# A change to a kernel

A Trainium2 kernel in Tile. Each change is traced through the code before it is run; then its result is given, and at the end why.

## The inputs

From the reference program:

~~~python
D_MODEL = 1024
BATCH = 1
SEQ = 2048
DEPTH = 1
HG_HEADS = 4
HG_KDIM = 128
HG_VDIM = 128
HG_WIDTH = HG_HEADS * HG_KDIM
CHUNK = 32
LRU_WIDTH = 512
LRU_BLOCKS = 8
LRU_BLOCK_DIM = LRU_WIDTH // LRU_BLOCKS
CONV_WIDTH = 4
LRU_C = 8.0
D_MIX = HG_WIDTH + LRU_WIDTH
D_IN = 4 * HG_WIDTH + 2 * LRU_WIDTH
D_FF = -(-8 * D_MODEL // (3 * 256)) * 256
EPS = 1e-6
kernel_name = 'hybrid_hgrn2_rglru_parallel_heads'
_drawn_inputs = setup_inputs
def setup_inputs(seed: int = 0) -> dict:
    key = jax.random.key(seed)
    ks = jax.random.split(key, 20)
    f32 = jnp.float32
    nrm = lambda k, shape, scale: (jax.random.normal(k, shape, f32) * scale)
    s_lru = jax.random.uniform(ks[12], (DEPTH, LRU_WIDTH), f32, 0.9, 0.999) ** (1.0 / LRU_C)
    return {
        'x': nrm(ks[0], (BATCH, SEQ, D_MODEL), 1.0),
        'mix_norm_w': 1.0 + nrm(ks[1], (DEPTH, D_MODEL), 0.02),
        'w_in': nrm(ks[2], (DEPTH, D_MODEL, D_IN), D_MODEL ** -0.5),
        'hg_lb': nrm(ks[3], (DEPTH + 1, HG_WIDTH), 0.5),
        'hg_norm_w': 1.0 + nrm(ks[4], (DEPTH, HG_VDIM), 0.02),
        'conv_w': nrm(ks[5], (DEPTH, CONV_WIDTH, LRU_WIDTH), CONV_WIDTH ** -0.5),
        'conv_b': nrm(ks[6], (DEPTH, LRU_WIDTH), 0.02),
        'lru_wa': nrm(ks[7], (DEPTH, LRU_BLOCKS, LRU_BLOCK_DIM, LRU_BLOCK_DIM), LRU_BLOCK_DIM ** -0.5),
        'lru_ba': nrm(ks[8], (DEPTH, LRU_WIDTH), 0.02),
        'lru_wx': nrm(ks[9], (DEPTH, LRU_BLOCKS, LRU_BLOCK_DIM, LRU_BLOCK_DIM), LRU_BLOCK_DIM ** -0.5),
        'lru_bx': nrm(ks[10], (DEPTH, LRU_WIDTH), 0.02),
        'lru_a': jnp.log(s_lru) - jnp.log1p(-s_lru),
        'w_out': nrm(ks[11], (DEPTH, D_MIX, D_MODEL), D_MIX ** -0.5),
        'ffn_norm_w': 1.0 + nrm(ks[13], (DEPTH, D_MODEL), 0.02),
        'w_gate_up': nrm(ks[14], (DEPTH, D_MODEL, 2 * D_FF), D_MODEL ** -0.5),
        'w_down': nrm(ks[15], (DEPTH, D_FF, D_MODEL), D_FF ** -0.5),
        'final_norm_w': 1.0 + nrm(ks[16], (D_MODEL,), 0.02),
    }
def setup_inputs(seed=0):
    import zlib
    import numpy as np
    out = dict(_drawn_inputs(seed))
    spreads = {}
    factors = {'mix_norm_w': 3.557,
     'hg_norm_w': 6.789,
     'lru_ba': 29.469,
     'lru_bx': 26.912,
     'ffn_norm_w': 11.897,
     'final_norm_w': 8.159,
     'conv_b': 3.298}
    for name, (base, spread) in spreads.items():
        noise = np.random.default_rng([zlib.crc32(name.encode()), seed]).standard_normal(out[name].shape)
        drawn = base * np.exp(spread * noise) if base else spread * noise
        out[name] = __import__('jax').numpy.asarray(drawn.astype(out[name].dtype))
    for name, factor in factors.items():
        out[name] = (out[name] * factor).astype(out[name].dtype)
    return out
~~~

## The kernel

This version passes the check below. Parts that the changes do not touch are left out, as marked.

~~~python
from contextlib import ExitStack
import concourse.bass as bass
import concourse.tile as tile
from concourse import mybir
from concourse._compat import with_exitstack
from concourse.masks import make_identity
F32 = mybir.dt.float32
F32R = mybir.dt.float32r
AF = mybir.ActivationFunctionType
ALU = mybir.AluOpType
P = 128
SEQ = 2048
D = 1024
KT = D // P
HEADS = 4
NU = 4
DFF = 2816
NF = DFF // P
EPS = 1e-6
T = 1024
CW = 512
NC = T // CW
TPC = CW // P
NTT = T // P
SUB = 32
NPAIR = NF // 2
C_LB0, C_LB1, C_CONVW, C_CONVB, C_BA, C_BX, C_A, C_NW, C_HN = 0, 4, 8, 24, 28, 32, 36, 40, 48
N_COLS = 49
@with_exitstack
def hybrid_layer(ctx: ExitStack, tc: tile.TileContext, x, x_t, norm_w, cols, w_in, gate_w, w_out, w_gu, w_down, out):
    nc = tc.nc
    const = ctx.enter_context(tc.tile_pool(name="const", bufs=1))
    sb = ctx.enter_context(tc.tile_pool(name="sb", bufs=1))
    small = ctx.enter_context(tc.tile_pool(name="small", bufs=2))
    psp = ctx.enter_context(tc.tile_pool(name="ps", bufs=4, space=bass.MemoryType.PSUM))
    dram = ctx.enter_context(tc.tile_pool(name="dram", bufs=1, space=bass.MemoryType.DRAM))
    def f(t):
        return t.bitcast(F32)
    def page(nm, dt=F32):
        return sb.tile([P, CW], dt, tag="pg", name=nm, bufs=16)
    def xin(nm):
        return sb.tile([P, CW], F32, tag="xin", name=nm, bufs=4)
    def block(nm, dt=F32R):
        return sb.tile([P, 4, CW], dt, tag="bt", name=nm, bufs=14)
    def wslot(nm, shape=(P, D)):
        return sb.tile(list(shape), F32R, tag="w", name=nm, bufs=9)
    def rawt(nm, shape=(P, D)):
        return sb.tile(list(shape), F32, tag="raw", name=nm, bufs=3)
    def late(nm):
        return sb.tile([P, CW], F32, tag="late", name=nm, bufs=5)
    def bank(nm):
        return psp.tile([P, CW], F32, tag="mm", name=nm)
    def aux(nm):
        return psp.tile([P, CW], F32, tag="aux", name=nm)
    ident = const.tile([P, P], F32, name="ident")
    make_identity(nc, ident)
    mask = const.tile([P, CW], mybir.dt.bfloat16, name="mask")
# ... lines 58 to 60 left out
    for i in range(2):
        s = const.tile([P, TPC, P], F32, name=f"sct{i}")
        nc.gpsimd.memset(s, 0.0)
        sc_t.append(s)
    carry = const.tile([P, 2, HEADS, P], F32, name="carry")
    nc.gpsimd.memset(carry[:, 0], 0.0)
    hist = const.tile([P, NU, 3], F32, name="hist")
    nc.gpsimd.memset(hist, 0.0)
    hst = const.tile([P, NU], F32, name="hst")
    nc.gpsimd.memset(hst, 0.0)
    v = nc.vector
    ones = const.tile([P, 1], F32, name="ones")
    nc.gpsimd.memset(ones, 1.0)
    tinies = const.tile([P, 17, 4], F32, name="tinies")
    n4 = [0]
    def tiny():
        n4[0] += 1
        return tinies[:, n4[0] - 1, :]
    mhalf = tiny()
    nc.gpsimd.memset(mhalf, -0.5)
    par = const.tile([P, N_COLS], F32, name="par")
# ... lines 82 to 87 left out
        nc.scalar.copy(out=gwh, in_=graw)
# ... lines 89 to 119 left out
    class Stream:
        def __init__(self, specs):
            self.specs, self.made, self.next = specs, {}, 0
        def emit(self, i):
            src, nm = self.specs[i]
            raw = rawt("raw_" + nm)
            nc.sync.dma_start(out=raw, in_=src)
            hi, lo = wslot("whi_" + nm), wslot("wlo_" + nm)
            nc.scalar.copy(out=hi, in_=raw)
            v.tensor_tensor(out=lo, in0=raw, in1=f(hi), op=ALU.subtract)
            self.made[i] = (hi, lo)
        def take(self, n=1):
            res = []
            for i in range(self.next, self.next + n):
                if i not in self.made:
                    self.emit(i)
                res.append(self.made.pop(i))
            self.next += n
            return res
        def ahead(self, n):
            for i in range(self.next, min(self.next + n, len(self.specs))):
                if i not in self.made:
                    self.emit(i)
    specs = []
    for half in range(2):
# ... lines 145 to 149 left out
    ws = Stream(specs)
    def wvec(i, nm):
        t = rawt(nm)
        nc.sync.dma_start(out=t, in_=norm_w[i].partition_broadcast(P))
        return t
    def rstd_of(parts, nm):
        ss = small.tile([P, 4], F32, tag="ss", name="ss_" + nm, bufs=6)
        for i, p in enumerate(parts):
            junk = late("jk_%s_%d" % (nm, i))
            nc.scalar.activation(out=junk, in_=p, func=AF.Square, scale=1.0 / 32.0, accum_out=ss[:, i : i + 1])
        rs = ss[:, 2:3]
        v.scalar_tensor_tensor(out=rs, in0=ss[:, 0:1], scalar=EPS, in1=ss[:, 1:2], op0=ALU.add, op1=ALU.add)
        nc.gpsimd.tensor_tensor(out=rs, in0=rs, in1=mhalf[:, 0:1], op=ALU.pow)
        return rs
    def split(dst, src, scale=None):
        if scale is None:
            nc.scalar.copy(out=dst[0], in_=src)
            v.tensor_tensor(out=dst[1], in0=src, in1=f(dst[0]), op=ALU.subtract)
        else:
            nc.scalar.activation(out=dst[0], in_=src, func=AF.Copy, scale=scale)
            v.scalar_tensor_tensor(out=dst[1], in0=src, scalar=scale, in1=f(dst[0]), op0=ALU.mult, op1=ALU.subtract)
    def act_tile(nm):
        return [[block(f"{nm}_{s}{n}") for n in range(2)] for s in range(2)]
    def part(xt, s, k, ts=slice(0, CW)):
        return xt[s][k // 4][:, k % 4, ts]
    def transposed(tt, n, src, nm):
        ps = aux("tp_%s_%d" % (nm, n))
        for j in range(4):
            nc.tensor.transpose(out=ps[:, j * P : (j + 1) * P], in_=src[:, j * P : (j + 1) * P], identity=ident)
        return ps.rearrange("p (k t) -> p k t", t=P)
    def transpose_in(dst, tt, n, src, nm, scale=None):
        split([dst[s][n][:, :, tt * P : (tt + 1) * P] for s in range(2)], transposed(tt, n, src, nm), scale)
    def feat_mm(w, xt, nm):
        ps = bank(nm)
        whi, wlo = w
        for k in range(KT):
            hi, lo = part(xt, 0, k), part(xt, 1, k)
            ks = slice(k * P, (k + 1) * P)
            nc.tensor.matmul(ps, lhsT=whi[:, ks], rhs=hi, start=(k == 0), stop=False)
            nc.tensor.matmul(ps, lhsT=wlo[:, ks], rhs=hi, start=False, stop=False)
            nc.tensor.matmul(ps, lhsT=whi[:, ks], rhs=lo, start=False, stop=(k == KT - 1))
        return ps
    def tok_mm(w4, xt, tt, nm):
        ps = bank(nm)
        tsl = slice(tt * P, (tt + 1) * P)
        for k in range(KT):
            whi, wlo = w4[k // 2]
            ks = slice((k % 2) * CW, (k % 2 + 1) * CW)
            hi, lo = part(xt, 0, k, tsl), part(xt, 1, k, tsl)
            nc.tensor.matmul(ps, lhsT=hi, rhs=whi[:, ks], start=(k == 0), stop=False)
            nc.tensor.matmul(ps, lhsT=hi, rhs=wlo[:, ks], start=False, stop=False)
            nc.tensor.matmul(ps, lhsT=lo, rhs=whi[:, ks], start=False, stop=(k == KT - 1))
        return ps
    def hg_pre(h, psq, psf, nm):
# ... lines 204 to 219 left out
        def q5(t):
            return t.rearrange("p (n c h s) -> p n c h s", c=2, h=2, s=SUB)
        def ha(t):
            return t.rearrange("p (m h s) -> p m h s", h=2, s=SUB)
# ... lines 224 to 226 left out
        eB = small.tile([P, TPC, 4], F32, tag="eB", name="eB" + nm)
        v.tensor_copy(out=eB, in_=eb.rearrange("p (n j s) -> p n j s", j=4, s=SUB)[:, :, :, SUB - 1])
        G = small.tile([P, TPC, 4], F32, tag="G", name="G" + nm)
# ... lines 230 to 234 left out
        def bc(t, j, w):
            return t[:, :, j : j + 1].broadcast_to([P, TPC, w])
        QI, W = page("QI" + nm), page("W" + nm)
        qv, ev, nv, iv, wv = q5(sq), q5(eb), q5(nx), q5(QI), q5(W)
        X, Y, A, B = 0, 1, 0, 1
# ... lines 240 to 259 left out
    def hg_mid(h, c, st, vt, nm):
        hs = slice(h * P, (h + 1) * P)
# ... lines 262 to 291 left out
        S = late("S" + nm)
# ... lines 293 to 298 left out
    def hg_post(h, st, vt, nm):
        hs = slice(h * P, (h + 1) * P)
# ... lines 301 to 306 left out
        ss = small.tile([P, TPC], F32, tag="oss", name="oss" + nm)
# ... lines 308 to 316 left out
    def lru_pre(u, psx, psg, nm):
        xp = sb.tile([P, CW + 4], F32, tag="pg", name="xp" + nm, bufs=16)
        v.tensor_copy(out=xp[:, 0:3], in_=hist[:, u, :])
        nc.scalar.copy(out=xp[:, 3 : 3 + CW], in_=psx)
# ... lines 321 to 324 left out
        def cw(k):
            return par[:, C_CONVW + k * 4 + u : C_CONVW + k * 4 + u + 1]
# ... lines 327 to 334 left out
    def lru_post(u, gl, xc, xh, xl, y, nm):
        pr, pi = aux("pr" + nm), aux("pi" + nm)
        for m, pg in enumerate((pr, pi)):
# ... lines 338 to 346 left out
        nc.scalar.activation(out=r, in_=r, func=AF.Exp, scale=nmsp[:, us])
        nc.gpsimd.tensor_tensor(out=ig, in0=ig, in1=xc, op=ALU.mult)
        v.tensor_tensor(out=xc, in0=r, in1=r, op=ALU.mult)
        v.scalar_tensor_tensor(out=t, in0=xc, scalar=1.0, in1=t, op0=ALU.add, op1=ALU.mult)
        nc.scalar.activation(out=t, in_=t, func=AF.Sqrt)
        v.tensor_tensor(out=ig, in0=ig, in1=t, op=ALU.mult)
        v.tensor_tensor_scan(out=t, data0=r, data1=ig, initial=hst[:, us], op0=ALU.mult, op1=ALU.add)
        nc.gpsimd.tensor_copy(out=hst[:, us], in_=t[:, CW - 1 : CW])
        v.tensor_tensor(out=y[:, u, :], in0=t, in1=gl, op=ALU.mult)
    def norm_first():
        xn = act_tile("xn0_0")
        for tt in range(TPC):
            nm = f"x0_0_{tt}"
            xs = load_x(0, 0, tt, nm)
            if tt == 0:
                wmix = wvec(0, "wmix")
                ws.ahead(2)
            rs = rstd_of(xs, nm)
            for n in range(2):
                v.scalar_tensor_tensor(
                    out=xs[n], in0=xs[n], scalar=rs, in1=wmix[:, n * CW : (n + 1) * CW], op0=ALU.mult, op1=ALU.mult
                )
                transpose_in(xn, tt, n, xs[n], nm)
        return xn
    def load_x(half, c, tt, nm):
        r0 = half * T + c * CW + tt * P
        xs = []
        for n in range(2):
            p = xin(f"{nm}_{n}") if half == 0 and c == 0 else page(f"{nm}_{n}")
            nc.sync.dma_start(out=p, in_=x[r0 : r0 + P, n * CW : (n + 1) * CW])
            xs.append(p)
        return xs
    def norm_steps(half, c):
        o = half * T + c * CW
        box = {}
        def stat(tt):
            nm = f"x{half}_{c}_{tt}"
            if tt == 0:
                box["dg"], box["pbc"] = late(f"dg{half}_{c}"), aux(f"tpb{half}_{c}")
            dg, pbc = box["dg"], box["pbc"]
            rs = rstd_of(load_x(half, c, tt, nm), nm)
            ts = slice(tt * P, (tt + 1) * P)
            nc.gpsimd.tensor_scalar(out=dg[:, ts], in0=ident, scalar1=rs, scalar2=None, op0=ALU.mult)
            nc.tensor.matmul(pbc[:, ts], lhsT=ones.broadcast_to([P, P]), rhs=dg[:, ts], start=True, stop=True)
        def apply(k):
            if k == 0:
                box["xn"] = act_tile(f"xn{half}_{c}")
            p = xin(f"xk{half}_{c}_{k}")
            nc.sync.dma_start(out=p, in_=x_t[k * P : (k + 1) * P, o : o + CW])
            v.scalar_tensor_tensor(
                out=p, in0=p, scalar=par[:, C_NW + k : C_NW + k + 1], in1=box["pbc"], op0=ALU.mult, op1=ALU.mult
            )
            split([part(box["xn"], s, k) for s in range(2)], p)
        return box, [lambda tt=tt: stat(tt) for tt in range(TPC)], [lambda k=k: apply(k) for k in range(KT)]
    def tt_(out, a, b, op, e=None):
        (e or v).tensor_tensor(out=out, in0=a, in1=b, op=op)
    LET = dict(p1="a", p2="b", p3="c", p4="d", p5="e", p6="f", p7="g")
    ADD, SUB_, MUL = ALU.add, ALU.subtract, ALU.mult
    def acts(src, nm):
        ops = {}
        held = []
        def put(name, k, p):
            split([ops[name][s][:, k, :] for s in range(2)], p)
        pages = {}
        def load(k):
            if k == 0:
                for name in ("p1", "p5", "p6", "p7", "p2"):
                    ops[name] = [block(f"act_{LET[name]}{s}_{nm}") for s in range(2)]
            b11, b12 = (xin(f"{t}{k}_{nm}") for t in ("b11_", "b12_"))
            b21, b22 = (page(f"{t}{k}_{nm}") for t in ("b21_", "b22_"))
            for p, n, c in ((b11, 0, 0), (b12, 0, 1), (b22, 1, 1), (b21, 1, 0)):
                nc.sync.dma_start(out=p, in_=src[n][k, :, c * CW : (c + 1) * CW])
            pages[k] = b11, b12, b21, b22
        def one(k):
            b11, b12, b21, b22 = pages[k]
            put("p1", k, b11)
            tt_(b11, b12, b11, SUB_)
            put("p5", k, b11)
        def two(k):
            b11, b12, b21, b22 = pages[k]
            tt_(b11, b22, b11, SUB_)
            tt_(b12, b22, b12, SUB_, nc.gpsimd)
            put("p2", k, b21)
            put("p6", k, b11)
            tt_(b21, b21, b11, SUB_)
            put("p7", k, b12)
            held.append((b22, b21))
        def rest(i):
            name = ("p3", "p4")[i]
            ops[name] = [block(f"act_{LET[name]}{s}_{nm}") for s in range(2)]
            for k in range(4):
                put(name, k, held[k][i])
        steps = [lambda: load(0)]
        for k in range(4):
            steps.append(lambda k=k: (one(k), load(k + 1) if k < 3 else None))
            steps.append(lambda k=k: two(k))
        return ops, steps, [lambda: rest(0), lambda: rest(1)]
    ORDER = ("p1", "p5", "p6", "p7", "p2", "p3", "p4")
    class Sums:
        def __init__(self, src, nm):
            self.src, self.nm, self.op, self.raw, self.done = src, nm, {}, [None, None], set()
        def load(self, i):
            r = rawt(f"raw{i}_{self.nm}", (P, 2, CW))
            nc.sync.dma_start(out=r, in_=self.src[:, :, i * CW : (i + 1) * CW].rearrange("u p k -> p u k"))
            self.raw[i] = r
        def make(self, i):
            (a11, a21), (a12, a22) = ([r[:, u, :] for u in range(2)] if r is not None else (None, None) for r in self.raw)
            nm, name = self.nm, ORDER[i]
            if name == "p1":
                x = a11
            elif name == "p5":
                self.s1 = x = late("s1" + nm)
                tt_(x, a21, a22, ADD)
            elif name == "p6":
                self.s2 = x = late("s2" + nm)
                tt_(x, self.s1, a11, SUB_)
            elif name == "p7":
                x = late("s3" + nm)
                tt_(x, a11, a21, SUB_)
            elif name == "p2":
                x = a12
            elif name == "p3":
                x = late("s4" + nm)
                tt_(x, a12, self.s2, SUB_)
            else:
                x = a22
            w = wslot(f"wgu_{LET[name]}_{nm}", (P, 2, CW))
            split([w[:, s, :] for s in range(2)], x)
            self.op[name] = w
    def product(ps, w, b, first):
        for k in range(4):
            ks = slice(k * P, (k + 1) * P)
            hi, lo = b[0][:, k, :], b[1][:, k, :]
            for n, (s, x) in enumerate(((0, hi), (1, hi), (0, lo))):
                nc.tensor.matmul(
                    ps, lhsT=w[:, s, ks], rhs=x, start=first and k + n == 0, stop=k == 3 and n == 2, skip_group_check=not first
                )
    quads = [(half, j, m) for half in range(2) for j in range(NPAIR) for m in range(2)]
    made = {}
    def sums(q):
        if q < len(quads) and q not in made:
            half, j, m = quads[q]
            f0 = m * NF + 2 * j
            made[q] = Sums(w_gu[f0 : f0 + 2], f"{half}_{j}_{m}")
        return made.get(q)
    def sums_start(q):
        s = sums(q)
        s.load(0)
        s.load(1)
    def ffn_up(half, bops, between=()):
        between = list(between)
        q0 = half * 2 * NPAIR
        for q in range(q0, q0 + 2 * NPAIR):
            _, j, m = quads[q]
            nm = f"{half}_{j}_{m}"
            s, nxt, nn = sums(q), sums(q + 1), sums(q + 2)
            mk = bank if m == 0 else aux
            b1, b3, b2, b4 = (mk(f"quad_{i}_{nm}") for i in "aefg")
            dst = dict(p1=b1, p5=b3, p6=b2, p7=b4, p2=b1, p3=b3, p4=b4)
            end = q == q0 + 2 * NPAIR - 1 and half == 0
            for i, name in enumerate(ORDER):
                if q == q0 and i not in s.done:
                    s.make(i)
                product(dst[name], s.op.pop(name), bops[name], i < 4)
                if name == "p1":
                    e1 = page("e1" + nm)
                    nc.scalar.copy(out=e1, in_=b1)
                elif name == "p5":
                    e5 = page("e5" + nm)
                    nc.scalar.copy(out=e5, in_=b3)
                elif name == "p6":
                    u2 = page("u2" + nm)
                    tt_(u2, e1, b2, ADD)
                elif name == "p7":
                    u3 = page("u3" + nm)
                    tt_(u3, u2, b4, ADD)
                    tt_(e5, u3, e5, ADD, nc.gpsimd)
                    if m == 0:
                        nc.scalar.activation(out=e5, in_=e5, func=AF.Silu)
                        sg22 = e5
                    else:
                        tt_(e5, e5, sg22, MUL, nc.gpsimd)
                        store(half, j, 1, 1, e5)
                elif name == "p2":
                    if m == 0:
                        sg11 = page("sg11" + nm)
                        nc.scalar.activation(out=sg11, in_=b1, func=AF.Silu)
                    else:
                        tt_(sg11, sg11, b1, MUL)
                        store(half, j, 0, 0, sg11)
                elif name == "p3":
                    tt_(e1, u2, b3, ADD)
                    if m == 0:
                        nc.scalar.activation(out=e1, in_=e1, func=AF.Silu)
                        sg12 = e1
                    else:
                        tt_(e1, e1, sg12, MUL)
                        store(half, j, 0, 1, e1)
                else:
                    tt_(u2, u2, b4, ADD)
                    if m == 0:
                        nc.scalar.activation(out=u2, in_=u2, func=AF.Silu)
                        sg21 = u2
                    else:
                        tt_(u2, u2, sg21, MUL)
                        store(half, j, 1, 0, u2)
                if nxt is not None and not end:
                    nxt.make(i)
                    nxt.done.add(i)
                if between:
                    between.pop(0)()
                if nn is not None and i in (0, 4) and quads[q + 2][0] == half:
                    nn.load(i // 4)
            made.pop(q)
    def store(half, j, u, c, p):
        nc.sync.dma_start(out=a_d[half][2 * j + u][c], in_=p)
    def ffn_down(half, c, extra=()):
        extra = list(extra)
        banks = [[(bank if n == 0 else aux)(f"pd{half}_{c}_{tt}_{n}") for n in range(2)] for tt in range(TPC)]
        ops = {}
        def ready(f):
            if f >= NF or f in ops:
                return
            nm = f"d{half}_{c}_{f}"
            p = xin("a" + nm)
            nc.sync.dma_start(out=p, in_=a_d[half][f][c])
            a = wslot("a" + nm, (P, 2, CW))
            split([a[:, s, :] for s in range(2)], p)
            raw = rawt("raw_" + nm)
            nc.sync.dma_start(out=raw, in_=w_down[f])
            hi, lo = wslot("whi_" + nm), wslot("wlo_" + nm)
            split((hi, lo), raw)
            ops[f] = (a, hi, lo)
        ready(0)
        for f in range(NF):
            ready(f + 1)
            ready(f + 2)
            a, whi, wlo = ops.pop(f)
            for tt in range(TPC):
                tsl = slice(tt * P, (tt + 1) * P)
                for n in range(2):
                    ps, nsl = banks[tt][n], slice(n * CW, (n + 1) * CW)
                    nc.tensor.matmul(ps, lhsT=a[:, 0, tsl], rhs=whi[:, nsl], start=(f == 0), stop=False)
                    nc.tensor.matmul(ps, lhsT=a[:, 0, tsl], rhs=wlo[:, nsl], start=False, stop=False)
                    nc.tensor.matmul(ps, lhsT=a[:, 1, tsl], rhs=whi[:, nsl], start=False, stop=(f == NF - 1))
            if f >= 6 and extra:
                extra.pop(0)()
        for e in extra:
            e()
        wfin = wvec(2, f"wfin{half}_{c}")
        for tt in range(TPC):
            g = c * TPC + tt
            r0 = half * T + g * P
            hp = []
            for n in range(2):
                p = page(f"hd{half}_{g}_{n}")
                nc.sync.dma_start(out=p, in_=h_d[half][g][n])
                tt_(p, p, banks[tt][n], ADD)
                hp.append(p)
            rs = rstd_of(hp, f"f{half}_{g}")
            for n in range(2):
                nsl = slice(n * CW, (n + 1) * CW)
                v.scalar_tensor_tensor(out=hp[n], in0=hp[n], scalar=rs, in1=wfin[:, nsl], op0=MUL, op1=MUL)
                nc.sync.dma_start(out=out[r0 : r0 + P, nsl], in_=hp[n])
    h_d = [[[dram.tile([P, CW], F32, name=f"h{i}_{g}_{n}") for n in range(2)] for g in range(NTT)] for i in range(2)]
    hn_d = [[dram.tile([4, P, T], F32, name=f"hn{i}_{n}") for n in range(2)] for i in range(2)]
    a_d = [[[dram.tile([P, CW], F32, name=f"a{i}_{k}_{c}") for c in range(2)] for k in range(NF)] for i in range(2)]
    bops = {}
    for half in range(2):
        t0 = half * T
        if half == 0:
            xt = [norm_first()]
            ws.ahead(4)
            nb, stats, applies = norm_steps(0, 1)
            for f_ in stats:
                f_()
            later = []
            lb, omlb, nomlb, msp, nmsp, gwh, gwl = parameters()
        for c in range(NC):
            if c == 1 and half == 0:
                for f_ in applies:
                    f_()
                xt.append(nb["xn"])
            xn = xt[c]
            if c == 0:
                wv = ws.take(4)
                vts = []
            vt = block(f"v{half}_{c}", F32)
            vts.append(vt)
            for tt in range(TPC):
                ps = tok_mm(wv, xn, tt, f"pv{half}_{c}_{tt}")
                nc.scalar.copy(out=vt[:, tt, :], in_=ps)
                if later:
                    later.pop(0)()
        ys = [block(f"y{half}_{c}", F32) for c in range(NC)]
        pend = []
        def run_pending():
            for p in pend:
                p.pop(0)()
            pend[:] = [p for p in pend if p]
        for s in range(8):
# ... lines 648 to 650 left out
            ws.ahead(2)
            for c in range(NC):
                nm = f"{half}_{s}_{c}"
                pa = feat_mm(wa, xt[c], "pa" + nm)
                run_pending()
                pb = feat_mm(wb, xt[c], "pb" + nm)
                if s % 2 == 0:
                    st = hg_pre(i, pa, pb, nm)
                    nxt = [
                        lambda i=i, st=st, c=c, nm=nm: hg_mid(i, c, st, vts[c], nm),
                        lambda i=i, st=st, c=c, nm=nm: hg_post(i, st, vts[c], nm),
                    ]
                else:
                    r = lru_pre(i, pa, pb, nm)
                    nxt = [lambda i=i, r=r, c=c, nm=nm: lru_post(i, *r, ys[c], nm)]
                pend.append(nxt)
        wg = ws.take(4)
        mixes = []
        for c in range(NC):
            for tt in range(TPC):
                ps = tok_mm(wg, xt[c], tt, f"pg{half}_{c}_{tt}")
                run_pending()
                sg = page(f"sg{half}_{c}_{tt}")
                nc.scalar.activation(out=sg, in_=ps, func=AF.Silu)
                v.tensor_tensor(out=vts[c][:, tt, :], in0=vts[c][:, tt, :], in1=sg, op=ALU.mult)
            mx = act_tile(f"mx{half}_{c}")
            for tt in range(TPC):
                transpose_in(mx, tt, 0, vts[c][:, tt, :], f"o{half}_{c}_{tt}", par[:, C_HN : C_HN + 1])
            for u in range(NU):
                split([part(mx, s, 4 + u) for s in range(2)], ys[c][:, u, :])
            mixes.append(mx)
        wffn = wvec(1, f"wffn{half}")
        if half == 0:
            boxes, steps = [], [[], []]
            for c in range(NC):
                nb, stats, applies = norm_steps(1, c)
                boxes.append(nb)
                steps[c] = stats + applies
        else:
            bops[0], st, last = acts(hn_d[0], "0")
            steps = [[], st]
        hp = {}
        def norm_h(half, g, wffn, hp):
            nm = f"hs{half}_{g}"
            rs = rstd_of(hp[g], nm)
            for n in range(2):
                p = hp[g][n]
                v.scalar_tensor_tensor(out=p, in0=p, scalar=rs, in1=wffn[:, n * CW : (n + 1) * CW], op0=MUL, op1=MUL)
                pt = transposed(g, n, p, nm)
                q = late(f"ht{nm}_{n}")
                nc.scalar.copy(out=q.rearrange("p (k t) -> p k t", t=P), in_=pt)
                nc.sync.dma_start(
                    out=hn_d[half][n][:, :, g * P : (g + 1) * P].rearrange("k p t -> p k t"), in_=q.rearrange("p (k t) -> p k t", t=P)
                )
        later = []
        for c in range(NC):
            todo = len(steps[c])
            for n in range(2):
                wo = ws.take(4)
                for tt in range(TPC):
                    g = c * TPC + tt
                    nm = f"h{half}_{g}_{n}"
                    xr = xin("xr" + nm)
                    nc.sync.dma_start(out=xr, in_=x[t0 + g * P : t0 + (g + 1) * P, n * CW : (n + 1) * CW])
                    ps = tok_mm(wo, mixes[c], tt, "po" + nm)
                    hp.setdefault(g, [None, None])[n] = page(nm)
                    v.tensor_tensor(out=hp[g][n], in0=xr, in1=ps, op=ALU.add)
                    nc.sync.dma_start(out=h_d[half][g][n], in_=hp[g][n])
                    if n == 1:
                        later.append(lambda half=half, g=g, wffn=wffn, hp=hp: norm_h(half, g, wffn, hp))
                    while len(later) > 1 and (n, c) != (1, 1):
                        later.pop(0)()
                    i = n * TPC + tt + 1
                    while steps[c] and todo - len(steps[c]) < -(-todo * i // 8):
                        steps[c].pop(0)()
                    if half == 1 and c == 1 and n == 1 and tt == 0:
                        sums_start(0)
                        sums(0).make(0)
                        sums(0).done.add(0)
        if half == 0:
            xt = [b["xn"] for b in boxes]
        else:
            first = sums(0)
            for i in range(1, 7):
                if i in (3, 5):
                    last.pop(0)()
                first.make(i)
                first.done.add(i)
            sums(1).load(0)
            sums(1).load(1)
    for half in range(2):
        ffn_up(half, bops[half], later if half == 0 else ())
        for c in range(NC):
            extra = ()
            if half == 0 and c == 1:
                bops[1], steps, last = acts(hn_d[1], "1")
                extra = steps + last
            ffn_down(half, c, extra)
        if half == 0:
            q = 2 * NPAIR
            sums_start(q)
            for i in range(7):
                sums(q).make(i)
                sums(q).done.add(i)
            sums(q + 1).load(0)
            sums(q + 1).load(1)
_INS = ["x", "x_t", "norm_w", "cols", "w_in", "gate_w", "w_out", "w_gu", "w_down"]
def _layout(i):
    import numpy as np
    a = {k: np.asarray(t) for k, t in i.items()}
    W = 512
    def by_rows(w):
        n = w.shape[1] // W
        w = w.reshape(4, 2, P, n, W).transpose(3, 0, 2, 1, 4)
        return w.reshape(n * 4, P, D)
    def by_cols(w):
        n = w.shape[1] // P
        return w.reshape(KT, P, n, P).transpose(2, 1, 0, 3).reshape(n, P, D)
    w = a["w_in"][0]
    q, f_, v_, g_, lx, lg = (w[:, j * W : (j + 1) * W] for j in range(6))
    units = [by_rows(v_)]
    for j in range(4):
        s = slice(j * P, (j + 1) * P)
        units += [by_cols(t[:, s]) for t in (q, f_, lx, lg)]
    units.append(by_rows(g_))
    def col(t):
        return t.reshape(-1, 4, P).transpose(2, 0, 1).reshape(P, -1)
    cols = [col(t) for t in (a["hg_lb"], a["conv_w"][0], a["conv_b"], a["lru_ba"], a["lru_bx"], a["lru_a"])]
    cols = np.concatenate(cols + [a["mix_norm_w"][0].reshape(KT, P).T, a["hg_norm_w"][0][:, None]], axis=1)
    gate_w = np.zeros((P, 2, NU, P), np.float32)
    for m, t in enumerate((a["lru_wa"][0], a["lru_wx"][0])):
        for b in range(8):
            o = (b % 2) * 64
            gate_w[o : o + 64, m, b // 2, o : o + 64] = t[b]
    return {
        "x": a["x"][0],
        "x_t": a["x"][0].T,
        "norm_w": np.stack([a["mix_norm_w"][0], a["ffn_norm_w"][0], a["final_norm_w"]]),
        "cols": cols,
        "w_in": np.concatenate(units, axis=0),
        "gate_w": gate_w.reshape(P, D),
        "w_out": by_rows(a["w_out"][0]),
        "w_gu": by_cols(a["w_gate_up"][0]),
        "w_down": a["w_down"][0].reshape(NF, P, D),
    }
def kernel(**inputs):
    import numpy as np
    import concourse.bacc as bacc
    from concourse.bass_utils import run_bass_kernel_spmd
    laid = _layout(inputs)
    nc = bacc.Bacc("TRN2", target_bir_lowering=False, num_devices=1, dynamic_dma_scratch_size=1024)
    arrays, args = {}, []
    for name in _INS:
        t = np.ascontiguousarray(laid[name])
        arrays["in_" + name] = t
        args.append(nc.dram_tensor("in_" + name, t.shape, mybir.dt.from_np(t.dtype), kind="ExternalInput").ap())
    o = nc.dram_tensor("out_h", (SEQ, D), mybir.dt.float32, kind="ExternalOutput").ap()
    with tile.TileContext(nc, schedule_with_timeline_sim=True) as tc:
        hybrid_layer(tc, *args, o)
    r = run_bass_kernel_spmd(nc, [arrays], core_ids=[0])
    return r.results[0]["out_h"].reshape(1, SEQ, D)
~~~

## The check

Each version is built for the chip and then run in the instruction-level simulator with its race detector on. The run must end, and the outputs must be finite and agree with the reference within bounds. A version can fail by a data race, a semaphore race, a deadlock, NaN or inf, wrong values, a read of memory that it has not written, or a refusal by the build. The simulator fills memory that was never written with NaN and refuses most reads of bytes that still belong to an earlier tile. Tile gives a tile its slot at its first write; tiles of one tag take their slots in the order in which the code first writes them, while other ready work may be reordered; a deadlock over slots is found when the kernel is built.

## Change 1, to the kernel above

~~~diff
--- before.py
+++ after.py
@@ -402,7 +402,7 @@
         (e or v).tensor_tensor(out=out, in0=a, in1=b, op=op)
     LET = dict(p1="a", p2="b", p3="c", p4="d", p5="e", p6="f", p7="g")
     ADD, SUB_, MUL = ALU.add, ALU.subtract, ALU.mult
-    def acts(src, nm):
+    def acts(src, nm, direct):
         ops = {}
         held = []
         def put(name, k, p):
@@ -410,10 +410,10 @@
         pages = {}
         def load(k):
             if k == 0:
-                for name in ("p1", "p5", "p6", "p7", "p2"):
+                for name in ("p1", "p5", "p6", "p7", "p2") + (("p3", "p4") if direct else ()):
                     ops[name] = [block(f"act_{LET[name]}{s}_{nm}") for s in range(2)]
             b11, b12 = (xin(f"{t}{k}_{nm}") for t in ("b11_", "b12_"))
-            b21, b22 = (page(f"{t}{k}_{nm}") for t in ("b21_", "b22_"))
+            b21, b22 = ((late if direct else page)(f"{t}{k}_{nm}") for t in ("b21_", "b22_"))
             for p, n, c in ((b11, 0, 0), (b12, 0, 1), (b22, 1, 1), (b21, 1, 0)):
                 nc.sync.dma_start(out=p, in_=src[n][k, :, c * CW : (c + 1) * CW])
             pages[k] = b11, b12, b21, b22
@@ -430,6 +430,9 @@
             put("p6", k, b11)
             tt_(b21, b21, b11, SUB_)
             put("p7", k, b12)
+            if direct:
+                put("p3", k, b22)
+                put("p4", k, b21)
             held.append((b22, b21))
         def rest(i):
             name = ("p3", "p4")[i]
@@ -440,7 +443,7 @@
         for k in range(4):
             steps.append(lambda k=k: (one(k), load(k + 1) if k < 3 else None))
             steps.append(lambda k=k: two(k))
-        return ops, steps, [lambda: rest(0), lambda: rest(1)]
+        return ops, steps, [] if direct else [lambda: rest(0), lambda: rest(1)]
     ORDER = ("p1", "p5", "p6", "p7", "p2", "p3", "p4")
     class Sums:
         def __init__(self, src, nm):
@@ -526,14 +529,14 @@
                         sg22 = e5
                     else:
                         tt_(e5, e5, sg22, MUL, nc.gpsimd)
-                        store(half, j, 1, 1, e5)
+                        a22 = e5
                 elif name == "p2":
                     if m == 0:
                         sg11 = page("sg11" + nm)
                         nc.scalar.activation(out=sg11, in_=b1, func=AF.Silu)
                     else:
                         tt_(sg11, sg11, b1, MUL)
-                        store(half, j, 0, 0, sg11)
+                        a11 = sg11
                 elif name == "p3":
                     tt_(e1, u2, b3, ADD)
                     if m == 0:
@@ -541,7 +544,7 @@
                         sg12 = e1
                     else:
                         tt_(e1, e1, sg12, MUL)
-                        store(half, j, 0, 1, e1)
+                        a21 = e1
                 else:
                     tt_(u2, u2, b4, ADD)
                     if m == 0:
@@ -549,7 +552,7 @@
                         sg21 = u2
                     else:
                         tt_(u2, u2, sg21, MUL)
-                        store(half, j, 1, 0, u2)
+                        store(half, j, a11, u2, a21, a22)
                 if nxt is not None and not end:
                     nxt.make(i)
                     nxt.done.add(i)
@@ -558,15 +561,32 @@
                 if nn is not None and i in (0, 4) and quads[q + 2][0] == half:
                     nn.load(i // 4)
             made.pop(q)
-    def store(half, j, u, c, p):
-        nc.sync.dma_start(out=a_d[half][2 * j + u][c], in_=p)
-    def ffn_down(half, c, extra=()):
-        extra = list(extra)
+    def store(half, j, a11, a12, a21, a22):
+        if (half, j) in PLAIN:
+            for u, c, p in ((0, 0, a11), (1, 0, a12), (0, 1, a21), (1, 1, a22)):
+                nc.sync.dma_start(out=a_d[half][2 * j + u][c], in_=p)
+            return
+        s1, s2, s3, s4 = (xin(f"as{i}_{half}_{j}") for i in range(4))
+        g = nc.gpsimd
+        tt_(s1, a21, a22, ADD, g)
+        tt_(s2, s1, a11, SUB_, g)
+        tt_(s3, a11, a21, SUB_, g)
+        tt_(s4, a12, s2, SUB_, g)
+        for name, p in (("p1", a11), ("p2", a12), ("p4", a22), ("p5", s1), ("p6", s2), ("p7", s3), ("p3", s4)):
+            nc.sync.dma_start(out=ao_d[half][name][j], in_=p)
+    def residual(half):
+        hp = [[page(f"hd{half}_{g}_{n}") for n in range(2)] for g in range(NTT)]
+        for g in range(NTT):
+            for n in range(2):
+                nc.sync.dma_start(out=hp[g][n], in_=h_d[half][g][n])
+        return hp
+    def down_plain(half, c, fs, hp, extra):
         banks = [[(bank if n == 0 else aux)(f"pd{half}_{c}_{tt}_{n}") for n in range(2)] for tt in range(TPC)]
         ops = {}
-        def ready(f):
-            if f >= NF or f in ops:
+        def ready(i):
+            if i >= len(fs) or i in ops:
                 return
+            f = fs[i]
             nm = f"d{half}_{c}_{f}"
             p = xin("a" + nm)
             nc.sync.dma_start(out=p, in_=a_d[half][f][c])
@@ -576,41 +596,154 @@
             nc.sync.dma_start(out=raw, in_=w_down[f])
             hi, lo = wslot("whi_" + nm), wslot("wlo_" + nm)
             split((hi, lo), raw)
-            ops[f] = (a, hi, lo)
+            ops[i] = (a, hi, lo)
         ready(0)
-        for f in range(NF):
-            ready(f + 1)
-            ready(f + 2)
-            a, whi, wlo = ops.pop(f)
+        for i in range(len(fs)):
+            ready(i + 1)
+            ready(i + 2)
+            a, whi, wlo = ops.pop(i)
             for tt in range(TPC):
                 tsl = slice(tt * P, (tt + 1) * P)
                 for n in range(2):
                     ps, nsl = banks[tt][n], slice(n * CW, (n + 1) * CW)
-                    nc.tensor.matmul(ps, lhsT=a[:, 0, tsl], rhs=whi[:, nsl], start=(f == 0), stop=False)
+                    nc.tensor.matmul(ps, lhsT=a[:, 0, tsl], rhs=whi[:, nsl], start=(i == 0), stop=False)
                     nc.tensor.matmul(ps, lhsT=a[:, 0, tsl], rhs=wlo[:, nsl], start=False, stop=False)
-                    nc.tensor.matmul(ps, lhsT=a[:, 1, tsl], rhs=whi[:, nsl], start=False, stop=(f == NF - 1))
-            if f >= 6 and extra:
+                    nc.tensor.matmul(ps, lhsT=a[:, 1, tsl], rhs=whi[:, nsl], start=False, stop=(i == len(fs) - 1))
+            if extra:
                 extra.pop(0)()
-        for e in extra:
-            e()
-        wfin = wvec(2, f"wfin{half}_{c}")
         for tt in range(TPC):
             g = c * TPC + tt
-            r0 = half * T + g * P
-            hp = []
             for n in range(2):
-                p = page(f"hd{half}_{g}_{n}")
-                nc.sync.dma_start(out=p, in_=h_d[half][g][n])
-                tt_(p, p, banks[tt][n], ADD)
-                hp.append(p)
-            rs = rstd_of(hp, f"f{half}_{g}")
-            for n in range(2):
-                nsl = slice(n * CW, (n + 1) * CW)
-                v.scalar_tensor_tensor(out=hp[n], in0=hp[n], scalar=rs, in1=wfin[:, nsl], op0=MUL, op1=MUL)
-                nc.sync.dma_start(out=out[r0 : r0 + P, nsl], in_=hp[n])
+                tt_(hp[g][n], hp[g][n], banks[tt][n], ADD)
+            finish(half, g, hp[g])
+    def finish(half, g, hp):
+        if g not in fin:
+            fin[g] = wvec(2, f"wfin{half}_{g}") if g % TPC == 0 else fin[g - 1]
+        r0 = half * T + g * P
+        rs = rstd_of(hp, f"f{half}_{g}")
+        for n in range(2):
+            nsl = slice(n * CW, (n + 1) * CW)
+            v.scalar_tensor_tensor(out=hp[n], in0=hp[n], scalar=rs, in1=fin[g][:, nsl], op0=MUL, op1=MUL)
+            nc.sync.dma_start(out=out[r0 : r0 + P, nsl], in_=hp[n])
+    fin = {}
+    DORDER = ("p1", "p2", "p6", "p5", "p3", "p7", "p4")
+    class Group:
+        def __init__(self, half, j0, n):
+            self.half, self.j0, self.n, self.nm = half, j0, n, f"{half}_{j0}"
+            self.a, self.w, self.b, self.raws = {}, {}, None, {}
+        def load(self):
+            wv = w_down[2 * self.j0 : 2 * (self.j0 + self.n)].rearrange("(g u) p (n w) -> u n p g w", u=2, n=2)
+            self.b = {}
+            for u, n in ((0, 0), (1, 0), (0, 1), (1, 1)):
+                t = block(f"wd{'ab'[u]}{'xy'[n]}_{self.nm}", F32)
+                nc.sync.dma_start(out=t[:, 0 : self.n, :], in_=wv[u, n])
+                self.b[u, n] = t
+        def fetch(self, i):
+            name = DORDER[i]
+            rs = []
+            for k in range(0, self.n, 2):
+                m = min(2, self.n - k)
+                r = rawt(f"ra_{LET[name]}{k}_{self.nm}", (P, 2, CW))
+                j = self.j0 + k
+                nc.sync.dma_start(out=r[:, 0:m, :], in_=ao_d[self.half][name][j : j + m].rearrange("g p t -> p g t"))
+                rs.append(r)
+            self.raws[i] = rs
+        def make(self, i, q):
+            name = DORDER[i]
+            if q >= self.n:
+                return
+            if q == 0:
+                self.w[name] = [block(f"wd_{LET[name]}{s}_{self.nm}") for s in range(2)]
+                self.a[name] = []
+            if q % 2 == 0:
+                self.a[name].append([wslot(f"aop_{LET[name]}{s}{q}_{self.nm}", (P, 2, CW)) for s in range(2)])
+            b = {k: t[:, q, :] for k, t in self.b.items()}
+            if name == "p6":
+                if q == 0:
+                    self.t2 = block(f"wdt_{self.nm}", F32)
+                tt_(self.t2[:, q, :], b[1, 1], b[0, 0], SUB_)
+            x = {"p1": b[0, 0], "p2": b[1, 0], "p5": b[0, 0], "p3": b[1, 1], "p7": b[0, 1], "p4": b[1, 0]}.get(name)
+            if name == "p6":
+                x = self.t2[:, q, :]
+            split([self.w[name][s][:, q, :] for s in range(2)], x)
+            split([self.a[name][q // 2][s][:, q % 2, :] for s in range(2)], self.raws[i][q // 2][:, q % 2, :])
+            if name == "p1":
+                tt_(b[0, 0], b[0, 1], b[0, 0], SUB_, nc.gpsimd)
+            elif name == "p6":
+                tt_(b[1, 0], b[1, 0], self.t2[:, q, :], SUB_, nc.gpsimd)
+                tt_(b[0, 1], b[1, 1], b[0, 1], SUB_, nc.gpsimd)
+    def down_quads(half, groups, hp, last):
+        groups = [Group(half, j0, n) for j0, n in groups]
+        seq = [(g, i) for g in groups for i in range(7)]
+        def fetch(s):
+            if s < len(seq):
+                seq[s][0].fetch(seq[s][1])
+        def make(s, q):
+            if s < len(seq):
+                seq[s][0].make(seq[s][1], q)
+        groups[0].load()
+        fetch(0)
+        for q in range(4):
+            make(0, q)
+        fetch(1)
+        for s, (gr, i) in enumerate(seq):
+            name, nm = DORDER[i], gr.nm
+            end = gr is groups[-1]
+            if name == "p1":
+                e1, e5 = {}, {}
+            if name in ("p1", "p5"):
+                ma = [bank(f"pda{name[1]}_{tt}_{nm}") for tt in range(TPC)]
+            elif name in ("p6", "p7"):
+                mb = [aux(f"pdb{name[1]}_{tt}_{nm}") for tt in range(TPC)]
+            ps_ = mb if name in ("p6", "p7", "p4") else ma
+            a, w = gr.a.pop(name), gr.w.pop(name)
+            first = name in ("p1", "p6", "p5", "p7")
+            for tt in range(TPC):
+                tsl = slice(tt * P, (tt + 1) * P)
+                ps = ps_[tt]
+                for q in range(gr.n):
+                    ahi, alo = (a[q // 2][z][:, q % 2, tsl] for z in range(2))
+                    whi, wlo = (w[z][:, q, :] for z in range(2))
+                    for n, (x, y) in enumerate(((ahi, whi), (ahi, wlo), (alo, whi))):
+                        nc.tensor.matmul(
+                            ps, lhsT=x, rhs=y, start=first and q + n == 0, stop=q == gr.n - 1 and n == 2, skip_group_check=not first
+                        )
+                h00, h01 = hp[tt]
+                h10, h11 = hp[TPC + tt]
+                if name == "p1":
+                    e1[tt] = late(f"e1_{tt}_{nm}")
+                    nc.scalar.copy(out=e1[tt], in_=ps)
+                elif name == "p2":
+                    tt_(h00, h00, ps, ADD)
+                elif name == "p6":
+                    tt_(e1[tt], e1[tt], ps, ADD)
+                    tt_(h01, h01, e1[tt], ADD, nc.gpsimd)
+                elif name == "p5":
+                    e5[tt] = xin(f"e5_{tt}_{nm}")
+                    nc.scalar.copy(out=e5[tt], in_=ps)
+                    tt_(h10, h10, e1[tt], ADD, nc.gpsimd)
+                elif name == "p3":
+                    tt_(h01, h01, ps, ADD)
+                    tt_(h11, h11, e1[tt], ADD, nc.gpsimd)
+                    if end and last:
+                        finish(half, tt, hp[tt])
+                elif name == "p7":
+                    tt_(e5[tt], e5[tt], ps, ADD)
+                    tt_(h11, h11, e5[tt], ADD, nc.gpsimd)
+                else:
+                    tt_(h10, h10, ps, ADD)
+                    if end and last:
+                        finish(half, TPC + tt, hp[TPC + tt])
+                make(s + 1, tt)
+                if tt == 1:
+                    fetch(s + 2)
+            if name == "p5" and not end:
+                groups[groups.index(gr) + 1].load()
     h_d = [[[dram.tile([P, CW], F32, name=f"h{i}_{g}_{n}") for n in range(2)] for g in range(NTT)] for i in range(2)]
     hn_d = [[dram.tile([4, P, T], F32, name=f"hn{i}_{n}") for n in range(2)] for i in range(2)]
-    a_d = [[[dram.tile([P, CW], F32, name=f"a{i}_{k}_{c}") for c in range(2)] for k in range(NF)] for i in range(2)]
+    PLAIN = [(0, j) for j in range(8, NPAIR)]
+    a_d = {0: {2 * j + u: [dram.tile([P, CW], F32, name=f"a{2 * j + u}_{c}") for c in range(2)] for _, j in PLAIN for u in range(2)}}
+    ao_d = [{name: dram.tile([NPAIR, P, CW], F32, name=f"ao{i}_{name}") for name in ORDER} for i in range(2)]
     bops = {}
     for half in range(2):
         t0 = half * T
@@ -687,22 +820,24 @@
                 boxes.append(nb)
                 steps[c] = stats + applies
         else:
-            bops[0], st, last = acts(hn_d[0], "0")
+            bops[0], st, last = acts(hn_d[0], "0", False)
             steps = [[], st]
         hp = {}
-        def norm_h(half, g, wffn, hp):
-            nm = f"hs{half}_{g}"
-            rs = rstd_of(hp[g], nm)
+        def scale_h(half, g, wffn, hp):
+            rs = rstd_of(hp[g], f"hs{half}_{g}")
             for n in range(2):
                 p = hp[g][n]
                 v.scalar_tensor_tensor(out=p, in0=p, scalar=rs, in1=wffn[:, n * CW : (n + 1) * CW], op0=MUL, op1=MUL)
-                pt = transposed(g, n, p, nm)
+        def turn_h(half, g, hp):
+            nm = f"hs{half}_{g}"
+            for n in range(2):
+                pt = transposed(g, n, hp[g][n], nm)
                 q = late(f"ht{nm}_{n}")
                 nc.scalar.copy(out=q.rearrange("p (k t) -> p k t", t=P), in_=pt)
                 nc.sync.dma_start(
                     out=hn_d[half][n][:, :, g * P : (g + 1) * P].rearrange("k p t -> p k t"), in_=q.rearrange("p (k t) -> p k t", t=P)
                 )
-        later = []
+        later, turns = [], []
         for c in range(NC):
             todo = len(steps[c])
             for n in range(2):
@@ -717,9 +852,13 @@
                     v.tensor_tensor(out=hp[g][n], in0=xr, in1=ps, op=ALU.add)
                     nc.sync.dma_start(out=h_d[half][g][n], in_=hp[g][n])
                     if n == 1:
-                        later.append(lambda half=half, g=g, wffn=wffn, hp=hp: norm_h(half, g, wffn, hp))
-                    while len(later) > 1 and (n, c) != (1, 1):
-                        later.pop(0)()
+                        later.append(lambda half=half, g=g, wffn=wffn, hp=hp: scale_h(half, g, wffn, hp))
+                        turns.append(lambda half=half, g=g, hp=hp: turn_h(half, g, hp))
+                    if (n, c) != (1, 1):
+                        if len(turns) > 2 or (n == 0 and turns):
+                            turns.pop(0)()
+                        if later:
+                            later.pop(0)()
                     i = n * TPC + tt + 1
                     while steps[c] and todo - len(steps[c]) < -(-todo * i // 8):
                         steps[c].pop(0)()
@@ -727,6 +866,7 @@
                         sums_start(0)
                         sums(0).make(0)
                         sums(0).done.add(0)
+        later = [lambda a=later, b=turns, i=i: ([a.pop(0)()] if a else 0, b.pop(0)() if i > 1 and b else 0) for i in range(7)]
         if half == 0:
             xt = [b["xn"] for b in boxes]
         else:
@@ -740,13 +880,14 @@
             sums(1).load(1)
     for half in range(2):
         ffn_up(half, bops[half], later if half == 0 else ())
-        for c in range(NC):
-            extra = ()
-            if half == 0 and c == 1:
-                bops[1], steps, last = acts(hn_d[1], "1")
-                extra = steps + last
-            ffn_down(half, c, extra)
+        hp = residual(half)
         if half == 0:
+            down_quads(0, ((0, 4), (4, 4)), hp, False)
+            bops[1], steps, last = acts(hn_d[1], "1", True)
+            extra = steps + last
+            for c in range(NC):
+                down_plain(0, c, range(16, NF), hp, extra)
+            fin.clear()
             q = 2 * NPAIR
             sums_start(q)
             for i in range(7):
@@ -754,6 +895,8 @@
                 sums(q).done.add(i)
             sums(q + 1).load(0)
             sums(q + 1).load(1)
+        else:
+            down_quads(1, ((0, 4), (4, 4), (8, 3)), hp, True)
 _INS = ["x", "x_t", "norm_w", "cols", "w_in", "gate_w", "w_out", "w_gu", "w_down"]
 def _layout(i):
     import numpy as np
~~~

### Trace

1. The diff, hunk by hunk.
 - `acts(src, nm, direct)`: with `direct`, 14 `bt` blocks are made, `b21_`/`b22_` move from `pg` to `late`, and p3 and p4 are put at once.
 - `ffn_up`: the four products are kept as `a11`, `u2`, `a21`, `a22` and stored together.
 - `store`: plain stores to `a_d`, or four `xin` sums and seven DMAs to `ao_d`.
 - `residual`: 16 `pg` tiles.
 - `down_plain` and `finish`: the old loop over `fs`, with `wfin` (`raw`) kept in `fin`.
 - `Group` and `down_quads`: blocks, `w` slots, `raw`, `late`, `xin`, four `mm` and four `aux` banks.
 - DRAM: `PLAIN`, `a_d` for f 16..21, and `ao_d`.
 - `norm_h` becomes `scale_h` and `turn_h`, with a new queue `turns` beside `later`.
 - Main loop: quads 0..7 then plain in half 0, all 11 in half 1.

2. Is the operand naming of `store` right? The old stores put e5 at (u,c)=(1,1), sg11 at (0,0), e1 at (0,1) and u2 at (1,0). The call is `store(half, j, a11, u2, a21, a22)`, and the plain branch writes a12=u2 to (1,0) and a21=e1 to (0,1), the same places. In the quad form rows are token halves c and the inner index is u, so A12 is (u=1,c=0), as named.

3. The algebra of the seven products. `store` gives s1=A21+A22, s2=s1−A11, s3=A11−A21, s4=A12−s2. In `Group.make`, after p1, b00 becomes B12−B11=T1. p2 copies B21 before p6 alters it. p6 forms t2=B22−T1, then b10=B21−T2 and b01=B22−B12. p5 reads T1, p3 B22, p7 T3, p4 B21−T2. Operand preparation is correct for each q because DORDER runs p1, p2, p6 first.

4. The output sums. `ma` holds P1, copied to e1, then P1+P2, added to h00. e1 gains P6, so U2 goes to h01, h10 and h11. The new `ma` holds P5 (to e5), then P5+P3, added to h01: U2+P5+P3. `mb` holds P7, so e5=P5+P7 goes to h11; then P7+P4 goes to h10. All four match the seven-product identity with the sign of T4 reversed.

5. PSUM accumulation. p2, p3 and p4 have `first` false and continue on the tile that p1, p5 or p7 started, with every column written. The Trainium skill's PSUM page says that without `first_mm` a matmul adds where the bit is set, and engine reads do not change bits. Each tt has its own full bank, so no other group clears it. `ma` is 4 of 4 `mm`, `mb` 4 of 4 `aux`.

6. Unwritten reads. Half 0 stores quads j=0..7 to `ao_d`, and groups (0,4),(4,4) read j 0..7. `PLAIN` is j=8,9,10, f=16..21, the keys of `a_d[0]`; `range(16, NF)` reads those. Half 1 stores 0..10 and reads (0,4),(4,4),(8,3). In the last group `t[:, 0 : self.n, :]` writes three of four rows; `q >= self.n` and `range(gr.n)` keep to three. Its second raw has m=1 and only q%2=0 is read. Nothing unwritten is met.

7. Can `pg` run out? `residual(0)` fills all 16 slots until `finish`. `down_quads` asks for no page, and `acts(hn_d[1], "1", True)` uses `late` and `xin`. `down_plain` asks for none either. The next page request is in `ffn_up(1)`, after the finishes. In `ffn_up`, with m=1, sg11, sg12, sg21, sg22 plus e1, e5, u2, u3 make 8.

8. Pages at the end of half 1's projection. c=0, n=1 turns g0 at tt=2 and g1 at tt=3. c=1, n=0 turns g2 and g3. c=1, n=1 leaves g4..7: 8 pages, with 8 held pages of `acts("0")`: exactly 16. `rest(0)` and `rest(1)` free eight before `ffn_up` asks for e1. No circle.

9. The new `later`. Its comprehension binds the old lists before the assignment. Entries i=0..3 scale g4..g7; entries i=2..5 turn g4..g7, so each turn follows its scale. In half 1 the V loop has 8 pops for 7 entries. In `ffn_up(0)` the seven fall in quad 0, whose products use `bank`, so `transposed` has `aux` to itself. `hn_d[1]` is therefore written before `acts("1")` reads it; its DRAM dependency is tracked.

10. `late`, 5 slots. Direct acts hold k and k+1: 4. c=0 of `down_plain` pops six extras, ending at `load(3)`, so k=2 and 3 hold four slots when `finish` asks for junk. Does that block? The junk tiles pass one after another through the fifth, each having only its activation. In `down_quads`, e1 takes 4 until p3; at p3, tt=0, e1[0] has its last read and junk takes the fifth slot.

11. `xin`, 4 slots. After `load(k+1)` four are held, and `ready` then asks for one before `two(k)` in code. `two(k)` asks for no `xin` or `late` tile, and its blocks are free since acts takes exactly 14 with none held by quads. It can run ahead and frees two, so the wait ends. At c=1, i=0 the same holds with `two(2)`, still in the shared `extra` list (9 entries: 6 then 3). e5 takes four from p5 to p7 and the store sums four in `ffn_up`, never together.

12. `raw`, 3 slots. At tt=1 of step s, raw 0 of s+1 is spent, one is held, two are fetched: 3. In half 1's last p3 step `wfin` also takes one. At tt=1: `wfin`, p7's second raw, p4's first. p4's second waits for `make(s+1, 2)`, which needs p7's second raw and slots already available, or for `wfin` ending at tt=3. Neither needs the waiting tile.

13. `w`, 9 slots: 4 for step s and 4 for s+1, 8. `down_plain`: three f's times 3, 9. `bt`, 14 slots: next group's load after p5 meets b10, b01, b11 and w of p5 and p3: 3+4+4=11. Later steps release as they add.

14. Legality. The GpSimd calls touch `late`, `xin`, `pg`, `bt` and no PSUM, as the Trainium skill's GPSIMD page requires. Vector adds take one PSUM input. `wv[u, n]` is [P, g, 512] against `t[:, 0:n, :]`, leading dimension partitions on the SBUF side. hi and lo operands are F32R written by engines. `fin` is cleared between halves, and g runs 0..3 then 4..7, so `fin[g - 1]` exists.

15. Precision. Added sums are fp32, with operands still split into hi and lo. Cancellation costs a few bits of fp32; `finish` normalises the result. Bounds are not printed, so this leaves a small doubt.

16. hg_mid, hg_post, hg_pre, hybrid_layer, lru_post, lru_pre and parameters are partly left out; the changed code does not rest on their hidden lines. No fault was found. The riskiest new access is the late p4 fetch while `wfin` holds a `raw` slot; `make(s + 1, tt)` at tt=2 frees its slot. The forecast is that the run ends with agreeing outputs, the remaining doubt lying in slot circles.

Verdict before the run: it passes the check (chance of passing: 83 in 100).

### Result

The version passed the check. It also gave the right result on a Trainium2 chip.

## Why change 1 passed

A near version deadlocked:

~~~text
DeadlockException: Deadlock detected!
Tile b22_0_1_11818 (needed by I-11821, InstDMACopy from kernel.py::418) is waiting for a slot of tag 'pg' of pool 'sb' (bufs=16); all of that tag's slots are held by hd0_0_0_10486, hd0_0_1_10487, hd0_1_0_10488, hd0_1_1_10489, hd0_2_0_10490, hd0_2_1_10491, hd0_3_0_10492, hd0_3_1_10493, hd0_4_0_10494, hd0_4_1_10495, hd0_5_0_10496, hd0_5_1_10497, hd0_6_0_10498, hd0_6_1_10499, hd0_7_0_10500, hd0_7_1_10501.
Tile ad0_0_20_11871 (needed by I-11872, InstDMACopy from kernel.py::589) is waiting for a slot of tag 'xin' of pool 'sb' (bufs=4); all of that tag's slots are held by b11_0_1_11815, b11_1_1_11863, b12_0_1_11816, b12_1_1_11864.
[cut]
~~~

From that version to this one:

~~~diff
--- before.py
+++ after.py
@@ -403,5 +403,5 @@
     LET = dict(p1="a", p2="b", p3="c", p4="d", p5="e", p6="f", p7="g")
     ADD, SUB_, MUL = ALU.add, ALU.subtract, ALU.mult
-    def acts(src, nm):
+    def acts(src, nm, direct):
         ops = {}
         held = []
@@ -411,8 +411,8 @@
         def load(k):
             if k == 0:
-                for name in ("p1", "p5", "p6", "p7", "p2"):
+                for name in ("p1", "p5", "p6", "p7", "p2") + (("p3", "p4") if direct else ()):
                     ops[name] = [block(f"act_{LET[name]}{s}_{nm}") for s in range(2)]
             b11, b12 = (xin(f"{t}{k}_{nm}") for t in ("b11_", "b12_"))
-            b21, b22 = (page(f"{t}{k}_{nm}") for t in ("b21_", "b22_"))
+            b21, b22 = ((late if direct else page)(f"{t}{k}_{nm}") for t in ("b21_", "b22_"))
             for p, n, c in ((b11, 0, 0), (b12, 0, 1), (b22, 1, 1), (b21, 1, 0)):
                 nc.sync.dma_start(out=p, in_=src[n][k, :, c * CW : (c + 1) * CW])
@@ -431,4 +431,7 @@
             tt_(b21, b21, b11, SUB_)
             put("p7", k, b12)
+            if direct:
+                put("p3", k, b22)
+                put("p4", k, b21)
             held.append((b22, b21))
         def rest(i):
@@ -441,5 +444,5 @@
             steps.append(lambda k=k: (one(k), load(k + 1) if k < 3 else None))
             steps.append(lambda k=k: two(k))
-        return ops, steps, [lambda: rest(0), lambda: rest(1)]
+        return ops, steps, [] if direct else [lambda: rest(0), lambda: rest(1)]
     ORDER = ("p1", "p5", "p6", "p7", "p2", "p3", "p4")
     class Sums:
@@ -818,5 +821,5 @@
                 steps[c] = stats + applies
         else:
-            bops[0], st, last = acts(hn_d[0], "0")
+            bops[0], st, last = acts(hn_d[0], "0", False)
             steps = [[], st]
         hp = {}
@@ -881,5 +884,5 @@
         if half == 0:
             down_quads(0, ((0, 4), (4, 4)), hp, False)
-            bops[1], steps, last = acts(hn_d[1], "1")
+            bops[1], steps, last = acts(hn_d[1], "1", True)
             extra = steps + last
             for c in range(NC):
~~~

The `pg` tag was the easiest to break. `residual(half)` makes 8 × 2 = 16 pages, all of `bufs=16`, and none is released before `finish` in `down_plain`, yet `acts(hn_d[1], ...)` runs inside that loop. The line that keeps it right is `((late if direct else page)(f"{t}{k}_{nm}") for t in ("b21_", "b22_"))` with `acts(hn_d[1], "1", True)`: no page is asked for while the 16 are held.

The near version took pages. Its message lists the sixteen `hd0_*` tiles as holders and `b22_0_1_11818` as waiting. Without b22, `two(0)` cannot run, so `b11_0`, `b12_0`, `b11_1`, `b12_1` keep all four `xin` slots and `ad0_0_20_11871` waits. Its matmuls gate the bank sums and hence `finish`, the only release of the `hd0` pages. That last link is read from the code, since the message is cut.

Moving to `late` is safe only because `put("p3", k, b22)` and `put("p4", k, b21)` end each pair inside `two(k)`. At most two pairs, four of five slots, are held, and the fifth serves `junk`. With `rest` kept, eight tiles would be held (not run). The fourteen blocks fit `bufs=14`.

The rule, that a tile waits until its tag has a free slot, comes from the message. The chip run also passed.

The trace in hindsight. The forecast was right. Step 7 decided it: `residual(0)` fills `pg`, and direct `acts` uses `late` and `xin`. Steps 10 and 11 close the rest of the circle, and step 11 names the same `xin` wait that the message shows.

Step 13 is false at "meets b10, b01, b11 and w of p5 and p3: 3+4+4=11". The last read of b11 is in the p3 `make`, and the last reads of p5's w blocks are the p5 matmuls. Both are written before that load, so in code order the count is 2+2+4=8, well under 14.

Step 16 ranked the late p4 `raw` fetch as riskiest. The near version's run points to `pg`. Step 15 rested on a guess about unprinted bounds, and the result settles it, along with the doubt about slot circles. No verdict rested on left-out lines.

To carry over. When a change keeps every slot of a tag held across a loop, check each helper interleaved in that loop for requests on that tag. If its tiles move to a smaller tag, check that they are released within the helper's own steps and that those held at once fit its slots.
